# Two-layer trunk: gated FFNs around a mixer of three attention forms

A Trainium2 kernel in Tile, and a series of changes to it. Each change is traced through the code, then its result is given.

Each of the two layers runs `ffn`, `mixer` and `ffn` over 256 tokens of width 1024, with the residual kept transposed in `xT`. `wchunk` loads a weight piece of at most 4 KiB per partition into `raw` and splits it into a high part `hi` (ScalarE) and a low part `lo` (VectorE); TensorE then multiplies high and low parts in three passes into PSUM banks. The mixer joins a forgetting attention, a latent attention with rotary keys and a gated delta rule, whose large intermediates share the `t4` tag of `big`. Most short-lived tiles share the tag `w2` in `wk`, and most statistics and the small per-head gates sit in single buffers of `sm`. The framework derives all waits from tile accesses, and a slot passes on only after every access to its earlier tile.

## The inputs

The reference program's inputs, by name, type and shape:

~~~text
x: float32 [1, 256, 1024]
positions: int32 [1, 256]
ffn1_norm: float32 [2, 1024]
ffn1_w_gu: float32 [2, 1024, 5632]
ffn1_w_down: float32 [2, 2816, 1024]
mix_norm: float32 [2, 1024]
w_in: float32 [2, 1024, 7096]
b_gate: float32 [2, 3072]
fox_b_f: float32 [2, 8]
mla_q_norm: float32 [2, 256]
mla_w_uq: float32 [2, 256, 768]
mla_kv_norm: float32 [2, 128]
mla_w_ukv: float32 [2, 128, 1024]
dn_conv_w: float32 [2, 4, 1536]
dn_a_log: float32 [2, 8]
dn_dt_bias: float32 [2, 8]
dn_o_norm: float32 [2, 64]
w_br_fox: float32 [2, 512, 1024]
w_br_mla: float32 [2, 512, 1024]
w_br_dn: float32 [2, 512, 1024]
w_out: float32 [2, 1024, 1024]
ffn2_norm: float32 [2, 1024]
ffn2_w_gu: float32 [2, 1024, 5632]
ffn2_w_down: float32 [2, 2816, 1024]
final_norm: float32 [1024]
~~~

## The kernel

This version passes the check below.

~~~python
from contextlib import ExitStack
import numpy as np
import concourse.bass as bass
import concourse.tile as tile
from concourse import mybir
from concourse._compat import with_exitstack
F32 = mybir.dt.float32
F32R = mybir.dt.float32r
I32 = mybir.dt.int32
AF = mybir.ActivationFunctionType
ALU = mybir.AluOpType
AX = mybir.AxisListType
PSUM = bass.MemoryType.PSUM
DRAM = bass.MemoryType.DRAM
P = 128
L = 2
T = 256
D = 1024
KD = D // P
DFF = 2816
NF = DFF // P
H = 8
EPS = 1e-6
NEG = -1.0e30
V_N1, V_NM, V_N2, V_BG, V_QN, V_KN, V_CW = 0, 8, 16, 24, 48, 50, 51
NV = 99
C_ID = 0
C_MA = 128
C_MU = C_MA + 384
C_LV = C_MU + 128
C_TRI = C_LV + 6 * 128
C_SEL = C_TRI + 128
C_KR = C_SEL + 2
C_SC = C_KR + 128
NC_ = C_SC + 6
@with_exitstack
def trunk(ctx, tc, x_in, pos_in, cst_in, vec_in, hv_in, onorm_in, fin_in,
          gu1_in, dw1_in, win_in, uq_in, ukv_in, br_in, wo_in, gu2_in, dw2_in, out, dbg=None):
    nc = tc.nc
    dbg = dbg or {}
    def tap(name, ap):
        if name in dbg:
            nc.gpsimd.dma_start(dbg[name], ap)
    pool = lambda name, bufs, **k: ctx.enter_context(tc.tile_pool(name=name, bufs=bufs, **k))
    const = pool("const", 1)
    raws = pool("raw", 4)
    his = pool("hi", 4)
    los = pool("lo", 4)
    xpool = pool("x", 1)
    big = pool("big", 1)
    wk = pool("wk", 2)
    sm = pool("sm", 1)
    vecs = pool("vecs", 1)
    psum_of = {t: pool("p" + t, 2, space=PSUM) for t in "mgac"}
    dram = pool("dram", 2, space=DRAM)
    def bank(tag):
        return psum_of[tag].tile([P, 512], F32, name="bank_" + tag)
    def big4(tag, dt=F32, bufs=None):
        return big.tile([P, 1024], dt, name="t4", bufs=NBIG)
    NBIG, NW2 = 22, 7
    cst = const.tile([P, NC_], F32, name="cst")
    nc.scalar.dma_start(cst, cst_in)
    ident = cst[:, C_ID:C_ID + P]
    attn_mask = cst[:, C_MA:C_MA + 384]
    upper_mask = cst[:, C_MU:C_MU + P]
    level_mask = [cst[:, C_LV + i * P:C_LV + (i + 1) * P] for i in range(6)]
    tri = cst[:, C_TRI:C_TRI + P]
    sel2 = cst[:, C_SEL:C_SEL + 2]
    krsel = cst[0:64, C_KR:C_KR + P]
    invf, phase, sgn, m64a, msign = [cst[:, C_SC + i:C_SC + i + 1] for i in range(5)]
    ones = const.tile([P, P], F32, name="ones")
    nc.gpsimd.memset(ones, 1.0)
    xT = xpool.tile([P, KD, T], F32, name="xT")
    nc.scalar.dma_start(xT, x_in)
    def tt(eng, o, a, b, op):
        eng.tensor_tensor(out=o, in0=a, in1=b, op=op)
    def stt(o, a, s, b, op0, op1):
        nc.vector.scalar_tensor_tensor(out=o, in0=a, scalar=s, in1=b, op0=op0, op1=op1)
    V, G = nc.vector, nc.gpsimd
    def rsqrt(a, shape, tag, tiles=None):
        y, t = tiles or [sm.tile(shape, F32, name=f"rs_{i}{tag}") for i in "yt"]
        V.tensor_scalar(out=y.bitcast(I32), in0=a.bitcast(I32), scalar1=1, scalar2=None,
                        op0=ALU.logical_shift_right)
        V.tensor_scalar(out=y.bitcast(I32), in0=y.bitcast(I32), scalar1=-1.0,
                        scalar2=float(0x5F3759DF), op0=ALU.mult, op1=ALU.add)
        for _ in range(3):
            tt(V, t, y, y, ALU.mult)
            stt(t, t, -0.5, a, ALU.mult, ALU.mult)
            stt(y, t, 1.5, y, ALU.add, ALU.mult)
        return y
    def wchunk(src, kt, cols):
        n = kt * cols
        raw = raws.tile([P, 1024], F32, name="raw")
        hi = his.tile([P, 1024], F32R, name="hi")
        lo = los.tile([P, 1024], F32R, name="lo")
        nc.sync.dma_start(raw[:, :n], src)
        nc.scalar.copy(hi[:, :n], raw[:, :n])
        tt(V, lo[:, :n], raw[:, :n], hi[:, :n].bitcast(F32), ALU.subtract)
        r = lambda t: t[:, :n].rearrange("p (k c) -> p k c", k=kt)
        return r(hi), r(lo)
    def mm_w(ps, w, c0, xs, k0, kt, first, last, ntile=2):
        wh, wl = w
        xh, xl = xs
        for k in range(kt):
            for j in range(ntile):
                o = ps[:, j * T:(j + 1) * T]
                cs = slice(c0 + j * P, c0 + (j + 1) * P)
                st = first and k == 0 and j == 0
                en = last and k == kt - 1 and j == ntile - 1
                nc.tensor.matmul(o, wh[:, k, cs], xh[:, k0 + k, :], start=st, stop=False)
                nc.tensor.matmul(o, wh[:, k, cs], xl[:, k0 + k, :], start=False, stop=False)
                nc.tensor.matmul(o, wl[:, k, cs], xh[:, k0 + k, :], start=False, stop=en)
    def mm_x(ps, w, c0, xs, k0, kt, first, last, cols=256, blks=(0, 1)):
        wh, wl = w
        xh, xl = xs
        for k in range(kt):
            for j, b in enumerate(blks):
                o = ps[:, j * cols:(j + 1) * cols]
                ts = slice(b * P, (b + 1) * P)
                st = first and k == 0 and j == 0
                en = last and k == kt - 1 and j == len(blks) - 1
                nc.tensor.matmul(o, xh[:, k0 + k, ts], wh[:, k, c0:c0 + cols], start=st, stop=False)
                nc.tensor.matmul(o, xh[:, k0 + k, ts], wl[:, k, c0:c0 + cols], start=False, stop=False)
                nc.tensor.matmul(o, xl[:, k0 + k, ts], wh[:, k, c0:c0 + cols], start=False, stop=en)
    def proj_w(ps, src, xs, kt=KD, k0=0, first=True, last=True):
        for q in range(0, kt, 4):
            n = min(4, kt - q)
            w = wchunk(src[:, q * 256:(q + n) * 256], n, 256)
            mm_w(ps, w, 0, xs, k0 + q, n, first and q == 0, last and q + n == kt)
    def proj_x(ps, src, xs, kt=KD):
        for q in range(0, kt, 4):
            n = min(4, kt - q)
            w = wchunk(src[:, q * 256:(q + n) * 256], n, 256)
            mm_x(ps, w, 0, xs, q, n, q == 0, q + n == kt)
    xh = xpool.tile([P, KD, T], F32R, name="xh")
    xl = xpool.tile([P, KD, T], F32R, name="xl")
    def bc2(row):
        return row[:, None, :].broadcast_to([P, 2, T])
    class Norm:
        def __init__(self, gain, split=True):
            self.gain, self.split = gain, split
            self.acc = sm.tile([P, 2, T], F32, name="nacc")
        def feed(self, dp):
            s = slice(2 * dp, 2 * dp + 2)
            if self.split:
                for kt in (2 * dp, 2 * dp + 1):
                    g = self.gain[:, kt:kt + 1]
                    nc.scalar.activation(xh[:, kt, :], xT[:, kt, :], AF.Copy, scale=g)
                    stt(xl[:, kt, :], xT[:, kt, :], g, xh[:, kt, :].bitcast(F32), ALU.mult, ALU.subtract)
            if dp == 0:
                nc.scalar.activation(self.acc, xT[:, s, :], AF.Square)
            else:
                sq = wk.tile([P, 2, T], F32, name="w2", bufs=NW2)
                nc.scalar.activation(sq, xT[:, s, :], AF.Square)
                tt(G, self.acc, self.acc, sq, ALU.add)
        def finish(self, bank_tag):
            ps = bank(bank_tag)
            for j in range(2):
                nc.tensor.matmul(ps[:, 0:T], ones, self.acc[:, j, :], start=(j == 0), stop=(j == 1))
            ss = sm.tile([P, T], F32, name="nss")
            V.tensor_scalar(out=ss, in0=ps[:, 0:T], scalar1=1.0 / D, scalar2=EPS, op0=ALU.mult, op1=ALU.add)
            return rsqrt(ss, [P, T], "n")
    def half(r):
        h = sm.tile([P, T], F32, name="hB")
        V.tensor_scalar(out=h, in0=r, scalar1=0.5, scalar2=None, op0=ALU.mult)
        return h
    TT = const.tile([P, 2, T], F32, name="TT")
    def rope_table():
        posi = big4("t", I32)[:, :T]
        nc.scalar.dma_start(posi, pos_in[None, :].broadcast_to([P, T]))
        pf = big4("t", F32)[:, :T]
        V.tensor_copy(pf, posi)
        ang = big4("t", F32)[:, :T]
        V.tensor_scalar(out=ang, in0=pf, scalar1=invf, scalar2=None, op0=ALU.mult)
        parts = []
        rest = ang
        for i in range(2):
            hr = big4("t", F32R)[:, :T]
            nc.scalar.copy(hr, rest)
            nr = big4("t", F32)[:, :T]
            tt(V, nr, rest, hr.bitcast(F32), ALU.subtract)
            parts.append(hr.bitcast(F32))
            rest = nr
        import math
        inv = 1.0 / (2.0 * math.pi)
        pieces = []
        left = inv
        for _ in range(4):
            m, e = math.frexp(left)
            c = math.ldexp(round(m * 2 ** 12), e - 12)
            pieces.append(c)
            left -= c
        acc = None
        magic = 1.5 * 2.0 ** 23
        for a in parts:
            for c in pieces:
                pr = big4("t", F32)[:, :T]
                V.tensor_scalar(out=pr, in0=a, scalar1=c, scalar2=None, op0=ALU.mult)
                rn = big4("t", F32)[:, :T]
                V.tensor_scalar(out=rn, in0=pr, scalar1=magic, scalar2=None, op0=ALU.add)
                V.tensor_scalar(out=rn, in0=rn, scalar1=-magic, scalar2=None, op0=ALU.add)
                na = big4("t", F32)[:, :T]
                tt(V, na, pr, rn, ALU.subtract)
                if acc is not None:
                    tt(V, na, na, acc, ALU.add)
                acc = na
        V.tensor_scalar(out=acc, in0=acc, scalar1=phase, scalar2=None, op0=ALU.add)
        rn = big4("t", F32)[:, :T]
        V.tensor_scalar(out=rn, in0=acc, scalar1=magic, scalar2=None, op0=ALU.add)
        V.tensor_scalar(out=rn, in0=rn, scalar1=-magic, scalar2=None, op0=ALU.add)
        tt(V, acc, acc, rn, ALU.subtract)
        sn = big4("t", F32)[:, :T]
        nc.scalar.activation(sn, acc, AF.Sin, scale=2.0 * math.pi * (1.0 - 1e-7))
        V.memset(TT, 1.0)
        V.tensor_scalar(out=TT[64:128, 0, :], in0=sn[64:128, :], scalar1=sgn[64:128], scalar2=None, op0=ALU.mult)
        V.tensor_scalar(out=TT[0:64, 1, :], in0=sn[0:64, :], scalar1=sgn[0:64], scalar2=None, op0=ALU.mult)
    def ffn(gu, dw, norm, next_norm):
        aT = []
        rB = hB = None
        for fp in range(NF // 2):
            pp = ("m", "a") if fp % 2 == 0 else ("c", "g")
            psg = bank(pp[0])
            proj_w(psg, gu[2 * fp], (xh, xl))
            if fp == 0:
                rB = norm.finish("a")
                hB = half(rB)
            psu = bank(pp[1])
            proj_w(psu, gu[2 * fp + 1], (xh, xl))
            u = wk.tile([P, 2, T], F32, name="w2", bufs=NW2)
            tt(V, u, psg.rearrange("p (j t) -> p j t", j=2), bc2(hB), ALU.mult)
            th = wk.tile([P, 2, T], F32, name="w2", bufs=NW2)
            nc.scalar.activation(th, u, AF.Tanh)
            stt(u, th, 1.0, u, ALU.add, ALU.mult)
            tt(V, u, u, psu.rearrange("p (j t) -> p j t", j=2), ALU.mult)
            if fp % 2 == 0:
                ah = big4("ah", F32R)
                al = big4("al", F32R)
                aT.append((ah.rearrange("p (k t) -> p k t", k=4), al.rearrange("p (k t) -> p k t", k=4)))
            ah, al = aT[-1]
            js = slice(2 * (fp % 2), 2 * (fp % 2) + 2)
            nc.scalar.copy(ah[:, js, :], u)
            tt(G, al[:, js, :], u, ah[:, js, :].bitcast(F32), ALU.subtract)
        for dp in range(4):
            ps = bank("m" if dp % 2 == 0 else "a")
            for i, a in enumerate(aT):
                kt = min(4, NF - 4 * i)
                proj_w(ps, dw[dp][:, 4 * i * 256:(4 * i + kt) * 256], a, kt, 0, i == 0, 4 * i + kt == NF)
            tmp = wk.tile([P, 2, T], F32, name="w2", bufs=NW2)
            tt(V, tmp, ps.rearrange("p (j t) -> p j t", j=2), bc2(hB), ALU.mult)
            xs = xT[:, 2 * dp:2 * dp + 2, :]
            tt(V, xs, xs, tmp, ALU.add)
            next_norm.feed(dp)
    vec = []
    for l in range(L):
        v = vecs.tile([P, NV], F32, name=f"vec{l}")
        nc.scalar.dma_start(v, vec_in[l])
        vec.append(v)
    fin = const.tile([P, KD], F32, name="fin")
    nc.scalar.dma_start(fin, fin_in)
    def mixer(l, norm, next_norm):
        vl = vec[l]
        xs = (xh, xl)
        win = win_in[l]
        view2 = lambda ps: ps.rearrange("p (j t) -> p j t", j=2)
        def small(shape, name, dt=F32):
            return sm.tile(shape, dt, name=name)
        hv = small([P, 4, 8], "hv")
        nc.scalar.dma_start(hv, hv_in[l][None, :, :].broadcast_to([P, 4, 8]))
        ong = small([P, 64], "ong")
        nc.scalar.dma_start(ong, onorm_in[l][None, :].broadcast_to([P, 64]))
        cwh = small([P, 12, 4], "cwh")
        V.tensor_scalar(out=cwh.rearrange("p a b -> p (a b)"), in0=vl[:, V_CW:V_CW + 48], scalar1=0.5, scalar2=None, op0=ALU.mult)
        bgh = small([P, 24], "bgh")
        V.tensor_scalar(out=bgh, in0=vl[:, V_BG:V_BG + 24], scalar1=0.5, scalar2=None, op0=ALU.mult)
        ps = bank("m")
        proj_w(ps, win[0], xs)
        rB = norm.finish("g")
        ps_r = bank("g")
        for b in range(2):
            nc.tensor.matmul(ps_r[:, b:b + 1], rB[0:1, b * P:(b + 1) * P], ones[0:1, 0:1], start=True, stop=True)
        rcol = small([P, 2], "rcol")
        V.tensor_copy(rcol, ps_r[:, 0:2])
        rcolh = small([P, 2], "rcolh")
        V.tensor_scalar(out=rcolh, in0=ps_r[:, 0:2], scalar1=0.5, scalar2=None, op0=ALU.mult)
        mc = small([P, 2, T], "mc")
        tt(V, mc, view2(ps), bc2(rB), ALU.mult)
        misc, ckv = mc[:, 0, :], mc[:, 1, :]
        tap(f"misc", misc)
        raw = []
        for g in range(3):
            r = big4("dnraw").rearrange("p (m t) -> p m t", m=4)
            for j in range(2):
                ps = bank("m")
                proj_w(ps, win[2 + 2 * g + j], xs)
                tt(V, r[:, 2 * j:2 * j + 2, :], view2(ps), bc2(rB), ALU.mult)
            raw.append(r)
        ps = bank("g")
        for b in range(2):
            nc.tensor.matmul(ps[:, 40 * b:40 * b + 40], misc[64:104, b * P:(b + 1) * P], ident[64:104, 64:104],
                             start=True, stop=True)
        colm = small([P, 2, 40], "colm")
        V.tensor_copy(colm, ps[:, 0:80].rearrange("p (b c) -> p b c", b=2))
        S3 = [P, 2, 16]
        hb16 = hv[:, 0:2, :].rearrange("p a h -> p (a h)")[:, None, :].broadcast_to(S3)
        arg = small(S3, "arg")
        tt(V, arg, colm[:, :, 0:16], hb16, ALU.add)
        V.tensor_scalar(out=arg[:, :, 0:8], in0=arg[:, :, 0:8], scalar1=-1.0, scalar2=None, op0=ALU.mult)
        ab = small(S3, "ab")
        stt(ab, arg, -1.0, arg, ALU.mult, ALU.max)
        ex = small(S3, "ex")
        nc.scalar.activation(ex, ab, AF.Exp, scale=-1.0)
        den = small(S3, "den")
        V.tensor_scalar(out=den, in0=ex, scalar1=2.0, scalar2=None, op0=ALU.add)
        V.reciprocal(out=den, in_=den)
        tt(V, ex, ex, den, ALU.mult)
        z2 = small(S3, "z2")
        tt(V, z2, ex, ex, ALU.mult)
        ser = small(S3, "ser")
        V.tensor_scalar(out=ser, in0=z2, scalar1=2.0 / 19.0, scalar2=2.0 / 17.0, op0=ALU.mult, op1=ALU.add)
        for c in (15, 13, 11, 9, 7, 5, 3, 1):
            tt(V, ser, ser, z2, ALU.mult)
            V.tensor_scalar(out=ser, in0=ser, scalar1=2.0 / c, scalar2=None, op0=ALU.add)
        tt(V, ser, ser, ex, ALU.mult)
        stt(ser, arg, 0.0, ser, ALU.max, ALU.add)
        coef = small([P, 16], "coef")
        nc.scalar.activation(coef, hv[:, 2:4, :].rearrange("p a h -> p (a h)"), AF.Exp)
        lg = small(S3, "lg")
        stt(lg, ser, -1.0, coef[:, None, :].broadcast_to(S3), ALU.mult, ALU.mult)
        beta = small([P, 2, 8], "beta")
        nc.scalar.activation(beta, colm[:, :, 32:40], AF.Tanh, scale=0.5)
        V.tensor_scalar(out=beta, in0=beta, scalar1=0.5, scalar2=0.5, op0=ALU.mult, op1=ALU.add)
        ps = bank("g")
        nc.tensor.matmul(ps[:, 0:16], tri, lg[:, 0, :], start=True, stop=True)
        nc.tensor.matmul(ps[:, 16:32], tri, lg[:, 1, :], start=True, stop=False)
        nc.tensor.matmul(ps[:, 16:24], ones, lg[:, 0, 0:8], start=False, stop=True)
        nc.tensor.matmul(ps[:, 32:40], ones, lg[:, 0, 8:16], start=True, stop=True)
        cum = small([P, 40], "cum")
        V.tensor_copy(cum, ps[:, 0:40])
        ps = bank("g")
        for b in range(2):
            nc.tensor.matmul(ps[0:16, b * P:(b + 1) * P], cum[:, 16 * b:16 * b + 16], ident, start=True, stop=True)
        rows = small([16, T], "rows")
        V.tensor_copy(rows, ps[0:16, 0:T])
        rd = dram.tile([16, T], F32, name="rd")
        nc.sync.dma_start(rd, rows)
        Dm = [big4("dm") for _ in range(2)]
        for i in range(2):
            nc.sync.dma_start(Dm[i].rearrange("p (h t) -> p h t", h=4),
                                rd[8 + 4 * i:12 + 4 * i, :][None, :, :].broadcast_to([P, 4, T]))
        def D_of(h, c):
            return Dm[h // 4][:, (h % 4) * T + c * P:(h % 4) * T + (c + 1) * P]
        for i in range(2):
            d = Dm[i].rearrange("p (h t) -> p h t", t=P)
            tt(G, d, d, upper_mask[:, None, :].broadcast_to([P, 8, P]), ALU.add)
        ngc = small([P, 2, 8], "ngc")
        V.tensor_scalar(out=ngc, in0=cum[:, 0:32].rearrange("p (c x) -> p c x", c=2)[:, :, 8:16], scalar1=-1.0,
                        scalar2=None, op0=ALU.mult)
        for h in range(H):
            for c in range(2):
                d = D_of(h, c)
                nc.scalar.activation(d, d, AF.Exp, bias=ngc[:, c, h:h + 1])
        egc = small([P, 8], "egc")
        nc.scalar.activation(egc, cum[:, 24:32], AF.Exp)
        kdec = small([P, 8], "kdec")
        tt(V, kdec, cum[:, 32:40], cum[:, 8:16], ALU.subtract)
        nc.scalar.activation(kdec, kdec, AF.Exp)
        act = []
        for g in range(3):
            o = big4("dnact").rearrange("p (m t) -> p m t", m=4)
            for m in range(4):
                w = cwh[:, 4 * g + m, :]
                r = raw[g][:, m, :]
                nc.scalar.activation(o[:, m, :], r, AF.Copy, scale=w[:, 3:4])
                for s in (1, 2, 3):
                    stt(o[:, m, s:], r[:, :T - s], w[:, 3 - s:4 - s], o[:, m, s:], ALU.mult, ALU.add)
            t = raw[g]
            nc.scalar.activation(t, o, AF.Tanh)
            stt(o.rearrange("p m t -> p (m t)"), t.rearrange("p m t -> p (m t)"), 1.0,
                o.rearrange("p m t -> p (m t)"), ALU.add, ALU.mult)
            act.append(o)
        kT, qT, vT = act
        ps = bank("g")
        for g in range(2):
            sq = big4("dnsq").rearrange("p (m t) -> p m t", m=4)
            nc.scalar.activation(sq, act[g], AF.Square)
            for c in range(2):
                for p in range(4):
                    nc.tensor.matmul(ps[:, 16 * g + 8 * c + 2 * p:16 * g + 8 * c + 2 * p + 2],
                                     sq[:, p, c * P:(c + 1) * P], sel2, start=True, stop=True)
        ss = small([P, 32], "dnss")
        V.tensor_scalar(out=ss, in0=ps[:, 0:32], scalar1=EPS, scalar2=None, op0=ALU.add)
        rs = rsqrt(ss, [P, 32], "d")
        irk = small([P, 2, 8], "irk")
        tt(V, irk, ss[:, 0:16].rearrange("p (c h) -> p c h", c=2), rs[:, 0:16].rearrange("p (c h) -> p c h", c=2), ALU.mult)
        bk = small([P, 2, 8], "bk")
        rk = rs[:, 0:16].rearrange("p (c h) -> p c h", c=2)
        tt(V, bk, rk, rk, ALU.mult)
        tt(V, bk, bk, beta, ALU.mult)
        rq = small([P, 2, 8], "rq")
        V.tensor_scalar(out=rq, in0=rs[:, 16:32].rearrange("p (c h) -> p c h", c=2), scalar1=0.125, scalar2=None, op0=ALU.mult)
        def heads(ap):
            return ap.rearrange("p (h e) -> p h e", e=64)
        def hb(col, n=8, rows=slice(0, P)):
            r = rows.stop - rows.start
            return col[rows, :, None].broadcast_to([r, n, 64])
        vr = big4("vr").rearrange("p (c f) -> p c f", c=2)
        for c in range(2):
            ps = bank("g")
            for p in range(4):
                nc.tensor.transpose(ps[:, p * P:(p + 1) * P], vT[:, p, c * P:(c + 1) * P], ident)
            tt(V, heads(vr[:, c, :]), heads(ps), hb(irk[:, c, :]), ALU.mult)
        ps = bank("g")
        for p in range(4):
            nc.tensor.transpose(ps[:, p * P:(p + 1) * P], kT[:, p, 0:P], ident)
        kn = wk.tile([P, 512], F32, name="kn", bufs=1)
        nc.scalar.copy(kn, ps)
        Nm, Qm, Um = {}, {}, {}
        four = lambda t: t.rearrange("p (h i) -> p h i", h=4)
        lv = lambda n: level_mask[n][:, None, :].broadcast_to([P, 4, P])
        idb = ident[:, None, :].broadcast_to([P, 4, P])
        gd = {}
        for c in range(2):
            cs = slice(c * P, (c + 1) * P)
            for par in range(2):
                rs_ = slice(64 * par, 64 * par + 64)
                if par == 0:
                    nq, ut = [big4("nq") for _ in range(2)], [big4("ut") for _ in range(2)]
                Nm[c, par] = four(nq[0][:, 512 * par:512 * par + 512])
                Qm[c, par] = four(nq[1][:, 512 * par:512 * par + 512])
                Um[c, par] = four(ut[0][:, 512 * par:512 * par + 512])
                gd[c, par] = four(ut[1][:, 512 * par:512 * par + 512])
                psG = four(bank("g"))
                for p in range(4):
                    nc.tensor.matmul(psG[:, p, :], kT[rs_, p, cs], kT[rs_, p, cs], start=True, stop=True)
                for p in range(4):
                    h = 2 * p + par
                    stt(Nm[c, par][:, p, :], psG[:, p, :], bk[:, c, h:h + 1], D_of(h, c), ALU.mult, ALU.mult)
                psQ = four(bank("g"))
                for p in range(4):
                    nc.tensor.matmul(psQ[:, p, :], kT[rs_, p, cs], qT[rs_, p, cs], start=True, stop=True)
                for p in range(4):
                    tt(V, Qm[c, par][:, p, :], psQ[:, p, :], D_of(2 * p + par, c), ALU.mult)
        groups = [(c, par) for c in range(2) for par in range(2)]
        for k in groups:
            tt(G, Um[k], Nm[k], lv(0), ALU.mult)
            tt(G, Um[k], idb, Um[k], ALU.subtract)
            V.transpose(gd[k].rearrange("p h i -> p (h i)"), Um[k].rearrange("p h i -> p (h i)"))
        for n in range(1, 6):
            for k in groups:
                psB = four(bank("g"))
                for p in range(4):
                    nc.tensor.matmul(psB[:, p, :], Nm[k][:, p, :], gd[k][:, p, :], start=True, stop=True)
                B = wk.tile([P, 4, P], F32, name="w2", bufs=NW2)
                tt(V, B, psB, lv(n), ALU.mult)
                psU = four(bank("g"))
                for p in range(4):
                    nc.tensor.matmul(psU[:, p, :], B[:, p, :], Um[k][:, p, :], start=True, stop=True)
                tt(V, Um[k], Um[k], psU, ALU.subtract)
                if n < 5:
                    V.transpose(gd[k].rearrange("p h i -> p (h i)"), Um[k].rearrange("p h i -> p (h i)"))
        odn = big4("odn").rearrange("p (c f) -> p c f", c=2)
        lo64, hi64 = slice(0, 64), slice(64, P)
        tmpE = None
        for c in range(2):
            R = vr[:, c, :]
            if c == 1:
                tmpE = big4("tmpE").rearrange("p (a f) -> p a f", a=2)
                for par in range(2):
                    rs_ = slice(64 * par, 64 * par + 64)
                    ps = bank("g")
                    for p in range(4):
                        nc.tensor.matmul(ps[:, p * 64:p * 64 + 64], kT[rs_, p, P:T], St[rs_, p * 64:p * 64 + 64],
                                         start=True, stop=True)
                        nc.tensor.matmul(ps[:, 256 + p * 64:256 + p * 64 + 64], qT[rs_, p, P:T],
                                         St[rs_, p * 64:p * 64 + 64], start=True, stop=True)
                    e4 = egc.rearrange("p (a b) -> p b a", b=2)[:, par, :, None].broadcast_to([P, 4, 64])
                    for j in range(2):
                        te = tmpE[:, j, :].rearrange("p (a b e) -> p b a e", b=2, e=64)[:, par]
                        tt(V, te, heads(ps[:, 256 * j:256 * j + 256]), e4, ALU.mult)
                tt(V, R, R, tmpE[:, 0, :], ALU.subtract)
            W = wk.tile([P, 512], F32, name="w2", bufs=NW2)
            Y = wk.tile([P, 512], F32, name="w2", bufs=NW2)
            hs = lambda h: slice(h * 64, h * 64 + 64)
            psY = bank("g")
            for h in range(H):
                nc.tensor.matmul(psY[lo64, hs(h)], Um[c, h % 2][lo64, h // 2, lo64], R[lo64, hs(h)], start=True, stop=True)
            nc.scalar.copy(Y[lo64, :], psY[lo64, :])
            tt(V, heads(W[lo64, :]), heads(psY[lo64, :]), hb(bk[:, c, :], rows=lo64), ALU.mult)
            psZ = bank("g")
            for h in range(H):
                nc.tensor.matmul(psZ[hi64, hs(h)], Nm[c, h % 2][lo64, h // 2, hi64], Y[lo64, hs(h)], start=True, stop=True)
            tt(V, Y[hi64, :], R[hi64, :], psZ[hi64, :], ALU.subtract)
            psX = bank("g")
            for h in range(H):
                nc.tensor.matmul(psX[hi64, hs(h)], Um[c, h % 2][hi64, h // 2, hi64], Y[hi64, hs(h)], start=True, stop=True)
            tt(V, heads(W[hi64, :]), heads(psX[hi64, :]), hb(bk[:, c, :], rows=hi64), ALU.mult)
            if c == 0:
                Wk = wk.tile([P, 512], F32, name="w2", bufs=NW2)
                tt(V, heads(Wk), heads(W), hb(kdec), ALU.mult)
                psS = bank("g")
                St = small([P, 256], "St")
                for par in range(2):
                    rs_ = slice(64 * par, 64 * par + 64)
                    for p in range(4):
                        h = 2 * p + par
                        nc.tensor.matmul(psS[rs_, p * 64:p * 64 + 64], kn[:, hs(h)], Wk[:, hs(h)], start=True, stop=True)
                V.tensor_copy(St, psS[:, 0:256])
            psO = bank("g")
            for h in range(H):
                nc.tensor.matmul(psO[:, hs(h)], Qm[c, h % 2][:, h // 2, :], W[:, hs(h)], start=True, stop=True)
            o = odn[:, c, :]
            if c == 0:
                nc.scalar.copy(o, psO)
            else:
                tt(V, o, tmpE[:, 1, :], psO, ALU.add)
            sq = wk.tile([P, 512], F32, name="w2", bufs=NW2)
            nc.scalar.activation(sq, o, AF.Square)
            s2 = small([P, 8], "s2")
            V.tensor_reduce(out=s2, in_=heads(sq), axis=AX.X, op=ALU.add)
            for _ in range(2):
                tt(V, s2, s2, rq[:, c, :], ALU.mult)
            V.tensor_scalar(out=s2, in0=s2, scalar1=1.0 / 64.0, scalar2=EPS, op0=ALU.mult, op1=ALU.add)
            f = rsqrt(s2, [P, 8], "o")
            tt(V, f, f, rq[:, c, :], ALU.mult)
            tt(V, heads(o), heads(o), hb(f), ALU.mult)
        fq = big4("fq").rearrange("p (m t) -> p m t", m=4)
        fk = big4("fk").rearrange("p (m t) -> p m t", m=4)
        fv = big4("fv").rearrange("p (b f) -> p b f", b=2)
        for p in range(4):
            ps = bank("m")
            proj_w(ps, win[8 + p], xs)
            v2 = view2(ps)
            tt(V, fq[:, p, :], v2[:, 0, :], rB, ALU.mult)
            tt(V, fk[:, p, :], v2[:, 1, :], rB, ALU.mult)
        for j in range(2):
            ps = bank("m")
            proj_x(ps, win[12 + j], xs)
            for b in range(2):
                nc.scalar.activation(fv[:, b, 256 * j:256 * j + 256], ps[:, 256 * b:256 * b + 256], AF.Copy,
                                     scale=rcol[:, b:b + 1])
        cc = []
        for i in range(4):
            t = big4("cc")[:, 0:768].rearrange("p (h s t) -> p h s t", h=2, s=3)
            src = rd[2 * i:2 * i + 2, :].rearrange("h (s t) -> h s t", s=2)[None, :, :, :]
            nc.sync.dma_start(t[:, :, 1:3, :], src.broadcast_to([P, 2, 2, P]))
            nc.sync.dma_start(t[:, :, 0, :], src[:, :, 0, :].broadcast_to([P, 2, P]))
            for s in (0, 2):
                tt(G, t[:, :, s, :], t[:, :, s, :], attn_mask[:, 0:P][:, None, :].broadcast_to([P, 2, P]), ALU.add)
            cc.append(t.rearrange("p h s t -> p h (s t)"))
        def attention(o, qf, kf, v, scale, minus):
            acc = [bank("c") for _ in range(2)]
            sums = small([P, 2, 8], "asum")
            for h in range(H):
                psL = bank("a")
                q, k = qf(h), kf(h)
                nc.tensor.matmul(psL[:, 0:P], q[:, 0:P], k[:, 0:P], start=True, stop=True)
                nc.tensor.matmul(psL[:, P:3 * P], q[:, P:T], k, start=True, stop=True)
                lgn = wk.tile([P, 384], F32, name="lgn")
                stt(lgn, psL[:, 0:384], -scale, minus(h), ALU.mult, ALU.add)
                mn = wk.tile([P, 3], F32, name="mn")
                V.tensor_reduce(out=mn, in_=lgn.rearrange("p (s t) -> p s t", s=3), axis=AX.X, op=ALU.min)
                tt(V, mn[:, 1:2], mn[:, 1:2], mn[:, 2:3], ALU.min)
                nc.scalar.activation(lgn[:, 0:P], lgn[:, 0:P], AF.Exp, scale=-1.0, bias=mn[:, 0:1],
                                     accum_out=sums[:, 0, h:h + 1])
                nc.scalar.activation(lgn[:, P:384], lgn[:, P:384], AF.Exp, scale=-1.0, bias=mn[:, 1:2],
                                     accum_out=sums[:, 1, h:h + 1])
                psT = bank("a")
                for s in range(3):
                    nc.tensor.transpose(psT[:, s * P:(s + 1) * P], lgn[:, s * P:(s + 1) * P], ident)
                pt = wk.tile([P, 384], F32, name="pt")
                nc.scalar.copy(pt, psT[:, 0:384])
                cs = slice(64 * h, 64 * h + 64)
                nc.tensor.matmul(acc[0][:, cs], pt[:, 0:P], v[:, 0, cs], start=True, stop=True)
                nc.tensor.matmul(acc[1][:, cs], pt[:, P:T], v[:, 0, cs], start=True, stop=False)
                nc.tensor.matmul(acc[1][:, cs], pt[:, T:384], v[:, 1, cs], start=False, stop=True)
            V.reciprocal(out=sums, in_=sums)
            for b in range(2):
                tt(V, heads(o[:, b, :]), heads(acc[b]), hb(sums[:, b, :]), ALU.mult)
        ofox = big4("ofox").rearrange("p (b f) -> p b f", b=2)
        attention(ofox, lambda h: fq[64 * (h % 2):64 * (h % 2) + 64, h // 2, :],
                  lambda h: fk[64 * (h % 2):64 * (h % 2) + 64, h // 2, :], fv, 0.125,
                  lambda h: cc[h // 2][:, h % 2, :])
        tap("ofox", ofox)
        ps = bank("m")
        proj_w(ps, win[1], xs)
        cqsl = big4("cqsl").rearrange("p (a b t) -> p a b t", a=2, b=2)
        cq, sl = cqsl[:, 0], cqsl[:, 1]
        tt(V, cq, view2(ps), bc2(rB), ALU.mult)
        lat = big4("lat", F32R).rearrange("p (a b t) -> p a b t", a=2, b=2)
        cqh, cql = lat[:, 0], lat[:, 1]
        ckh = wk.tile([P, 1, T], F32R, name="ckh", bufs=1)
        ckl = wk.tile([P, 1, T], F32R, name="ckl", bufs=1)
        for j in range(3):
            a, hi, lo = (cq[:, j, :], cqh[:, j, :], cql[:, j, :]) if j < 2 else (ckv, ckh[:, 0, :], ckl[:, 0, :])
            g = vl[:, V_QN + j:V_QN + j + 1]
            nc.scalar.activation(hi, a, AF.Copy, scale=g)
            stt(lo, a, g, hi.bitcast(F32), ALU.mult, ALU.subtract)
        sql = big4("sql").rearrange("p (a t) -> p a t", a=4)
        nc.scalar.activation(sql[:, 0:2, :], cq, AF.Square)
        nc.scalar.activation(sql[:, 2, :], ckv, AF.Square)
        ps = bank("a")
        nc.tensor.matmul(ps[:, 0:T], ones, sql[:, 0, :], start=True, stop=False)
        nc.tensor.matmul(ps[:, 0:T], ones, sql[:, 1, :], start=False, stop=True)
        nc.tensor.matmul(ps[:, T:512], ones, sql[:, 2, :], start=True, stop=True)
        V.tensor_scalar(out=sl[:, 0, :], in0=ps[:, 0:T], scalar1=1.0 / 256, scalar2=EPS, op0=ALU.mult, op1=ALU.add)
        V.tensor_scalar(out=sl[:, 1, :], in0=ps[:, T:512], scalar1=1.0 / 128, scalar2=EPS, op0=ALU.mult, op1=ALU.add)
        rlt = big4("rlt")
        rl = rsqrt(sl.rearrange("p a t -> p (a t)"), None, "l", (rlt[:, 0:512], rlt[:, 512:1024])).rearrange("p (a t) -> p a t", a=2)
        ps = bank("a")
        for b in range(2):
            nc.tensor.matmul(ps[:, b:b + 1], rl[0:1, 1, b * P:(b + 1) * P], ones[0:1, 0:1], start=True, stop=True)
        rck = small([P, 2], "rck")
        V.tensor_copy(rck, ps[:, 0:2])
        qf = [big4("qf").rearrange("p (h t) -> p h t", h=4) for _ in range(2)]
        kf = [big4("kf").rearrange("p (h t) -> p h t", h=4) for _ in range(2)]
        mv = big4("mv").rearrange("p (b f) -> p b f", b=2)
        tr = wk.tile([P, 512], F32, name="w2", bufs=NW2)[0:64, 0:T]
        tt(V, tr, misc[0:64, :], TT[0:64, 1, :], ALU.mult)
        ps = bank("a")
        nc.tensor.matmul(ps[:, 0:T], krsel, tr, start=True, stop=True)
        for i in range(2):
            nc.scalar.copy(kf[i][64:P, 0::2, :], ps[64:P, None, 0:T].broadcast_to([64, 2, T]))
            nc.scalar.copy(kf[i][0:64, 1::2, :], ps[0:64, None, 0:T].broadcast_to([64, 2, T]))
        mulq = wk.tile([P, 2, T], F32, name="w2", bufs=NW2)
        tt(V, mulq, TT, bc2(rl[:, 0, :]), ALU.mult)
        wu = [wchunk(uq_in[l][:, 1024 * k:1024 * k + 1024], 1, 1024) for k in range(2)]
        for p in range(4):
            ps = bank("m")
            for k in range(2):
                mm_w(ps, wu[k], 256 * p, (cqh, cql), k, 1, k == 0, k == 1)
            tt(V, qf[p // 2][:, 2 * (p % 2):2 * (p % 2) + 2, :], view2(ps), mulq, ALU.mult)
        wu = wchunk(ukv_in[l], 1, 1024)
        for g in range(2):
            ps = bank("m")
            mm_w(ps, wu, 256 * g, (ckh, ckl), 0, 1, True, True)
            for j in range(2):
                for par in range(2):
                    r = slice(64 * par, 64 * par + 64)
                    tt(V, kf[g][r, 2 * j + par, :], ps[r, j * T:(j + 1) * T], rl[r, 1, :], ALU.mult)
        for b in range(2):
            ps = bank("m")
            mm_x(ps, wu, 512, (ckh, ckl), 0, 1, True, True, cols=512, blks=(b,))
            nc.scalar.activation(mv[:, b, :], ps, AF.Copy, scale=rck[:, b:b + 1])
        omla = big4("omla").rearrange("p (b f) -> p b f", b=2)
        attention(omla, lambda h: qf[h // 4][:, h % 4, :], lambda h: kf[h // 4][:, h % 4, :], mv, 96.0 ** -0.5,
                  lambda h: attn_mask)
        tap("omla", omla)
        zt = big4("zt").rearrange("p (b f) -> p b f", b=2)
        for j in range(2):
            ps = bank("m")
            proj_x(ps, win[14 + j], xs)
            for b in range(2):
                nc.scalar.activation(zt[:, b, 256 * j:256 * j + 256], ps[:, 256 * b:256 * b + 256], AF.Copy,
                                     scale=rcolh[:, b:b + 1])
        for b in range(2):
            th = wk.tile([P, 512], F32, name="w2", bufs=NW2)
            nc.scalar.activation(th, zt[:, b, :], AF.Tanh)
            stt(zt[:, b, :], th, 1.0, zt[:, b, :], ALU.add, ALU.mult)
            tt(G, heads(zt[:, b, :]), heads(zt[:, b, :]), ong[:, None, :].broadcast_to([P, 8, 64]), ALU.mult)
            tt(G, odn[:, b, :], odn[:, b, :], zt[:, b, :], ALU.mult)
        tap("odn", odn)
        y = [big4("y").rearrange("p (m t) -> p m t", m=4) for _ in range(2)]
        for i, o in enumerate((ofox, omla, odn)):
            oh = big4("oh", F32R).rearrange("p (k t) -> p k t", k=4)
            ol = big4("ol", F32R).rearrange("p (k t) -> p k t", k=4)
            for kp in range(2):
                ps = bank("a")
                for j in range(2):
                    k = 2 * kp + j
                    for b in range(2):
                        nc.tensor.transpose(ps[:, j * T + b * P:j * T + (b + 1) * P], o[:, b, k * P:(k + 1) * P], ident)
                s = slice(2 * kp, 2 * kp + 2)
                nc.scalar.copy(oh[:, s, :], view2(ps))
                tt(V, ol[:, s, :], view2(ps), oh[:, s, :].bitcast(F32), ALU.subtract)
            for m in range(4):
                psg = bank("m")
                proj_w(psg, win[16 + 4 * i + m], xs)
                gt = wk.tile([P, 2, T], F32, name="w2", bufs=NW2)
                tt(V, gt, view2(psg), bc2(rB), ALU.mult)
                for j in range(2):
                    c = 8 * i + 2 * m + j
                    nc.scalar.activation(gt[:, j, :], gt[:, j, :], AF.Tanh, scale=0.5, bias=bgh[:, c:c + 1])
                psb = bank("c")
                proj_w(psb, br_in[l, i, m], (oh, ol), kt=4)
                ys = y[m // 2][:, 2 * (m % 2):2 * (m % 2) + 2, :]
                if i == 0:
                    stt(ys, gt, 1.0, view2(psb), ALU.add, ALU.mult)
                else:
                    stt(gt, gt, 1.0, view2(psb), ALU.add, ALU.mult)
                    tt(G, ys, ys, gt, ALU.add)
        yh = [big4("yh", F32R).rearrange("p (m t) -> p m t", m=4) for _ in range(2)]
        yl = [big4("yl", F32R).rearrange("p (m t) -> p m t", m=4) for _ in range(2)]
        for m in range(4):
            s = slice(2 * (m % 2), 2 * (m % 2) + 2)
            nc.scalar.copy(yh[m // 2][:, s, :], y[m // 2][:, s, :])
            tt(G, yl[m // 2][:, s, :], y[m // 2][:, s, :], yh[m // 2][:, s, :].bitcast(F32), ALU.subtract)
        for dp in range(4):
            ps = bank("m")
            for i in range(2):
                proj_w(ps, wo_in[l, dp][:, 1024 * i:1024 * i + 1024], (yh[i], yl[i]), 4, 0, i == 0, i == 1)
            xsl = xT[:, 2 * dp:2 * dp + 2, :]
            stt(xsl, view2(ps), 0.5, xsl, ALU.mult, ALU.add)
            next_norm.feed(dp)
    n = Norm(vec[0][:, V_N1:V_N1 + KD])
    for dp in range(4):
        n.feed(dp)
    rope_table()
    tap("TT", TT)
    for l in range(L):
        nm = Norm(vec[l][:, V_NM:V_NM + KD])
        ffn(gu1_in[l], dw1_in[l], n, nm)
        tap(f"x1_{l}", xT)
        n2 = Norm(vec[l][:, V_N2:V_N2 + KD])
        mixer(l, nm, n2)
        tap(f"x2_{l}", xT)
        if l + 1 < L:
            n = Norm(vec[l + 1][:, V_N1:V_N1 + KD])
        else:
            n = Norm(None, split=False)
        ffn(gu2_in[l], dw2_in[l], n2, n)
        tap(f"x3_{l}", xT)
    rB = n.finish("g")
    for dp in range(4):
        o = wk.tile([P, 2, T], F32, name="w2", bufs=NW2)
        for j in range(2):
            kt = 2 * dp + j
            stt(o[:, j, :], xT[:, kt, :], fin[:, kt:kt + 1], rB, ALU.mult, ALU.mult)
        (nc.sync if dp % 2 == 0 else nc.scalar).dma_start(out[:, 2 * dp:2 * dp + 2, :], o)
def _chunks(w, cols):
    k, n = w.shape
    return np.ascontiguousarray(
        w.reshape(k // P, P, n // cols, cols).transpose(2, 1, 0, 3)).reshape(n // cols, P, (k // P) * cols)
def _cols(v):
    return v.reshape(-1, P).T
def _win_order():
    z = -1
    misc = np.full(P, z)
    kr = 1928 + np.arange(32)
    misc[0:32] = kr
    misc[32:64] = np.concatenate([kr[16:], kr[:16]])
    misc[64:72] = 1536 + np.arange(8)
    misc[72:80] = 4016 + np.arange(8)
    misc[96:104] = 4008 + np.arange(8)
    cols = [misc, 1800 + np.arange(128), 1544 + np.arange(256),
            2472 + np.arange(512), 1960 + np.arange(512), 2984 + np.arange(512)]
    for p in range(4):
        cols += [0 + 128 * p + np.arange(128), 512 + 128 * p + np.arange(128)]
    cols += [1024 + np.arange(512), 3496 + np.arange(512), 4024 + np.arange(3072)]
    return np.concatenate(cols)
def _uq_order():
    cols = []
    for h in range(H):
        b = 96 * h
        nope = b + np.arange(64)
        r = b + 64 + np.arange(32)
        rs = np.concatenate([r[16:], r[:16]])
        cols += [nope, r, rs] if h % 2 == 0 else [r, rs, nope]
    return np.concatenate(cols)
def _ukv_order():
    k = [128 * h + np.arange(64) for h in range(H)]
    v = [128 * h + 64 + np.arange(64) for h in range(H)]
    return np.concatenate(k + v)
def _constants():
    c = np.zeros((P, NC_), np.float32)
    i = np.arange(P)
    c[:, C_ID:C_ID + P] = np.eye(P)
    low = np.where(i[None, :] <= i[:, None], 0.0, -NEG)
    c[:, C_MA:C_MA + P] = low
    c[:, C_MA + 256:C_MA + 384] = low
    c[:, C_MU:C_MU + P] = np.where(i[None, :] >= i[:, None], 0.0, NEG)
    for n in range(6):
        s = 1 << n
        bi, bj = i[:, None] // s, i[None, :] // s
        m = (bi % 2 == 1) & (bj == bi - 1)
        m = m.T if n == 0 else m
        c[:, C_LV + n * P:C_LV + (n + 1) * P] = m
    c[:, C_TRI:C_TRI + P] = i[None, :] >= i[:, None]
    c[:64, C_SEL] = 1.0
    c[64:, C_SEL + 1] = 1.0
    for m in range(P):
        c[m % 32, C_KR + m] = 1.0
        c[32 + m % 32, C_KR + m] = 1.0
    half = 16
    invf = (np.float32(10000.0) ** (-np.arange(half, dtype=np.float32) / np.float32(half))).astype(np.float32)
    c[:, C_SC] = invf[i % 16]
    c[:, C_SC + 1] = np.where((i // 32) % 2 == 0, 0.25, 0.0)
    c[:, C_SC + 2] = np.where(((i // 32) % 2 == 1) & ((i % 32) < 16), -1.0, 1.0)
    return c
_OUTS = [((P, KD, T), "float32")]
def _pack(a):
    g = {k: np.asarray(v) for k, v in a.items()}
    f = {}
    f["x"] = np.ascontiguousarray(g["x"].reshape(T, KD, P).transpose(2, 1, 0))
    f["pos"] = np.ascontiguousarray(g["positions"].reshape(T))
    f["cst"] = _constants()
    vec = np.zeros((L, P, NV), np.float32)
    for l in range(L):
        vec[l, :, V_N1:V_N1 + 8] = _cols(g["ffn1_norm"][l])
        vec[l, :, V_NM:V_NM + 8] = _cols(g["mix_norm"][l])
        vec[l, :, V_N2:V_N2 + 8] = _cols(g["ffn2_norm"][l])
        vec[l, :, V_BG:V_BG + 24] = _cols(g["b_gate"][l])
        vec[l, :, V_QN:V_QN + 2] = _cols(g["mla_q_norm"][l])
        vec[l, :, V_KN:V_KN + 1] = _cols(g["mla_kv_norm"][l])
        cw = g["dn_conv_w"][l]
        cw = np.concatenate([cw[:, 512:1024], cw[:, 0:512], cw[:, 1024:1536]], axis=1)
        vec[l, :, V_CW:V_CW + 48] = cw.T.reshape(12, P, 4).transpose(1, 0, 2).reshape(P, 48)
    f["vec"] = vec
    z8 = np.zeros((L, H), np.float32)
    f["hv"] = np.stack([g["fox_b_f"], g["dn_dt_bias"], z8, g["dn_a_log"]], axis=1)
    f["onorm"] = np.ascontiguousarray(g["dn_o_norm"])
    f["fin"] = np.ascontiguousarray(_cols(g["final_norm"]))
    worder = _win_order()
    for s in ("1", "2"):
        gu = g[f"ffn{s}_w_gu"]
        w = np.stack([gu[:, :, :DFF].reshape(L, D, NF // 2, 1, 256), gu[:, :, DFF:].reshape(L, D, NF // 2, 1, 256)],
                     axis=3).reshape(L, D, 2 * DFF)
        f["gu" + s] = np.stack([_chunks(w[l], 256) for l in range(L)])
        f["dw" + s] = np.stack([_chunks(g[f"ffn{s}_w_down"][l], 256) for l in range(L)])
    win = np.zeros((L, D, len(worder)), np.float32)
    win[:, :, worder >= 0] = g["w_in"][:, :, worder[worder >= 0]]
    f["win"] = np.stack([_chunks(win[l], 256) for l in range(L)])
    f["uq"] = np.stack([_chunks(g["mla_w_uq"][l][:, _uq_order()], 1024)[0] for l in range(L)])
    f["ukv"] = np.stack([_chunks(g["mla_w_ukv"][l][:, _ukv_order()], 1024)[0] for l in range(L)])
    f["br"] = np.stack([np.stack([_chunks(g[b][l], 256) for b in ("w_br_fox", "w_br_mla", "w_br_dn")])
                        for l in range(L)])
    f["wo"] = np.stack([_chunks(g["w_out"][l], 256) for l in range(L)])
    order = ["x", "pos", "cst", "vec", "hv", "onorm", "fin", "gu1", "dw1", "win", "uq", "ukv", "br", "wo", "gu2", "dw2"]
    return {k: f[k] for k in order}
def kernel(**inputs):
    import concourse.bacc as bacc
    from concourse.bass_utils import run_bass_kernel_spmd
    nc = bacc.Bacc("TRN2", target_bir_lowering=False, num_devices=1)
    arrays, args = {}, []
    for name, a in _pack(inputs).items():
        arrays[f"in_{name}_dram"] = a
        args.append(nc.dram_tensor(f"in_{name}_dram", a.shape, mybir.dt.from_np(a.dtype), kind="ExternalInput").ap())
    for i, (shape, dtype) in enumerate(_OUTS):
        args.append(nc.dram_tensor(f"out_{i}_dram", shape, mybir.dt.from_np(np.dtype(dtype)),
                                   kind="ExternalOutput").ap())
    with tile.TileContext(nc) as tc:
        trunk(tc, *args)
    r = run_bass_kernel_spmd(nc, [arrays], core_ids=[0])
    got = np.asarray(r.results[0]["out_0_dram"])
    return np.ascontiguousarray(got.transpose(2, 1, 0).reshape(1, T, D))
~~~

## The check

Each version is built for the chip and then run in the instruction-level simulator with its race detector on. The run must end, and the outputs must be finite and agree with the reference within bounds. A version can fail by a data race (a PSUM bank conflict among them), a semaphore race, a deadlock, NaN or inf, wrong values, a read of memory that it has not written, or a refusal by the build. The simulator fills memory that was never written with NaN and refuses most reads of bytes that still belong to an earlier tile. Tile gives a tile its slot at its first write; tiles of one tag take their slots in the order in which the code first writes them, while other ready work may be reordered; a deadlock over slots is found when the kernel is built.

## Change 1, to the kernel above

~~~diff
--- before.py
+++ after.py
@@ -43,7 +43,7 @@
             nc.gpsimd.dma_start(dbg[name], ap)
     pool = lambda name, bufs, **k: ctx.enter_context(tc.tile_pool(name=name, bufs=bufs, **k))
     const = pool("const", 1)
-    raws = pool("raw", 4)
+    raws = pool("raw", 5)
     his = pool("hi", 4)
     los = pool("lo", 4)
     xpool = pool("x", 1)
~~~

The change raises the `raw` weight-staging pool from four buffers to five and leaves the `hi` and `lo` pools at four. Two things are to be checked: whether all pools together still fit in a partition of SBUF with one more 4 KiB slot, and whether each `raw` slot is refilled by `nc.sync.dma_start` only after the copy and the subtraction in `wchunk` have read it.

`raws = pool("raw", 5)` holds five `[P, 1024]` F32 tiles of 4,096 bytes per partition, 20,480 bytes; `hi` and `lo` keep 16,384 each. With tiles padded to 32 bytes, `const` takes 9,280, `x` 24,576, `big` 22 × 4,096 = 90,112 and `wk` 24,640. These sum to 201,856 bytes.

The Trainium skill's page "SBUF — State Buffer" gives a partition 224 KiB less 16 KiB of descriptor scratch, 212,992 bytes, so at most 11,136 are left when `sm` is placed. In `sm`, `nacc` and `mc` take 2,048 each, `rs_yn`, `rs_tn`, `nss`, `hB`, `rows` and `St` 1,024 each, and the small tiles 3,136 together. That is 13,376 bytes, at least 2,240 more than remain.

A `raw` tile is read only by `nc.scalar.copy(hi[:, :n], raw[:, :n])` and by the `ALU.subtract` into `lo`. Its slot is released after both, so the sixth `nc.sync.dma_start` waits for them and the refill order holds. The pools still do not fit, and the build cannot place `sm`.

Verdict: the build refuses it.

Result: the version was refused by the build.

~~~text
ValueError: Not enough space for pool "sm" with 13.0625 kb per partition, max_allocated=0 in MemoryType.SB. There was 10.71875 kb per partition left
  Pool allocated at kernel.py:44
  line 841, in kernel: trunk(tc, *args)
~~~

## Change 2, to the kernel above

~~~diff
--- before.py
+++ after.py
@@ -57,7 +57,7 @@
         return psum_of[tag].tile([P, 512], F32, name="bank_" + tag)
     def big4(tag, dt=F32, bufs=None):
         return big.tile([P, 1024], dt, name="t4", bufs=NBIG)
-    NBIG, NW2 = 22, 7
+    NBIG, NW2 = 24, 7
     cst = const.tile([P, NC_], F32, name="cst")
     nc.scalar.dma_start(cst, cst_in)
     ident = cst[:, C_ID:C_ID + P]
~~~

The change raises `NBIG`, the number of slots shared by all `t4` tiles from `big4`, from 22 to 24. Two things are to be checked: whether the `big` pool with two more 4 KiB slots fits in a partition of SBUF beside the other pools, and whether every `t4` tile in `mixer` is last read before its slot passes to a later one under the new rotation.

`return big.tile([P, 1024], dt, name="t4", bufs=NBIG)` makes every slot 4,096 bytes per partition, so 24 slots take 98,304. Before `sm` the code opens `const` with 9,280 bytes, `raw`, `hi` and `lo` with 49,152 together, `x` with 24,576, and after `big` comes `wk` with 24,640. The sum is 205,952.

The Trainium skill's page "SBUF — State Buffer" leaves 208 KiB of a partition after the descriptor scratch, 212,992 bytes, so `sm` is offered at most 7,040. Its tiles `nacc` and `mc` need 2,048 each and `rs_yn`, `rs_tn`, `nss`, `hB`, `rows` and `St` 1,024 each. These eight alone are 10,240 bytes, and the small tiles add 3,136.

In `mixer` a `t4` slot changes hands only after every access to its tile: `Dm` is held until the last `D_of` read, `vT` until the transposes that fill `vr`. Two more slots shorten no lifetime, so the rotation is safe. The space is not there, and the build stops at `sm`.

Verdict: the build refuses it.

Result: the version was refused by the build.

~~~text
ValueError: Not enough space for pool "sm" with 13.0625 kb per partition, max_allocated=0 in MemoryType.SB. There was 6.71875 kb per partition left
  Pool allocated at kernel.py:44
  line 841, in kernel: trunk(tc, *args)
~~~

## Change 3, to the kernel above

~~~diff
--- before.py
+++ after.py
@@ -43,9 +43,9 @@
             nc.gpsimd.dma_start(dbg[name], ap)
     pool = lambda name, bufs, **k: ctx.enter_context(tc.tile_pool(name=name, bufs=bufs, **k))
     const = pool("const", 1)
-    raws = pool("raw", 4)
-    his = pool("hi", 4)
-    los = pool("lo", 4)
+    raws = pool("raw", 3)
+    his = pool("hi", 3)
+    los = pool("lo", 3)
     xpool = pool("x", 1)
     big = pool("big", 1)
     wk = pool("wk", 2)
@@ -57,7 +57,7 @@
         return psum_of[tag].tile([P, 512], F32, name="bank_" + tag)
     def big4(tag, dt=F32, bufs=None):
         return big.tile([P, 1024], dt, name="t4", bufs=NBIG)
-    NBIG, NW2 = 22, 7
+    NBIG, NW2 = 25, 7
     cst = const.tile([P, NC_], F32, name="cst")
     nc.scalar.dma_start(cst, cst_in)
     ident = cst[:, C_ID:C_ID + P]
~~~

The change cuts the `raw`, `hi` and `lo` pools from four buffers to three and raises `NBIG` from 22 to 25. Two things are to be checked: whether the slots removed from the weight pools pay for those added to `big` within a partition of SBUF, and whether three `hi` and `lo` slots cover the chunks held at once, including the two in `wu`.

`raw`, `hi` and `lo` each give up one slot of 4,096 bytes per partition, 12,288 in all, and `NBIG` going from 22 to 25 adds 3 × 4,096 = 12,288. The pools now take `const` 9,280, weights 36,864, `x` 24,576, `big` 102,400, `wk` 24,640, `sm` 13,376 and `vecs` 832. The sum is 211,968 bytes, the same as in the kernel above, which builds, and below the 212,992 left by 224 KiB less the 16 KiB scratch. All pools fit.

In `proj_w` and `proj_x` each chunk is read by its own `mm_w` or `mm_x` before the next `wchunk` call. The list `wu` holds two chunks while the four `mm_w` rounds read them, and no `wchunk` stands inside that loop. The following `wu = wchunk(ukv_in[l], 1, 1024)` can take the third slot of `hi` and `lo`.

So at most two chunks are live at any line. First writes follow code order, and the earliest pending one always finds a slot or waits only on accesses coded before it. No refill can overtake those reads.

Verdict: it passes the check.

Result: the version passed the check.

## Change 4, to the kernel above

~~~diff
--- before.py
+++ after.py
@@ -57,7 +57,7 @@
         return psum_of[tag].tile([P, 512], F32, name="bank_" + tag)
     def big4(tag, dt=F32, bufs=None):
         return big.tile([P, 1024], dt, name="t4", bufs=NBIG)
-    NBIG, NW2 = 22, 7
+    NBIG, NW2 = 25, 7
     cst = const.tile([P, NC_], F32, name="cst")
     nc.scalar.dma_start(cst, cst_in)
     ident = cst[:, C_ID:C_ID + P]
~~~

The change raises `NBIG`, the slot count of the shared `t4` tag, from 22 to 25 and alters no other pool. Two things are to be checked: whether `mixer` and `ffn` release `t4` tiles in an order that lets every later first write obtain a slot, and whether three further 4 KiB slots fit in a partition of SBUF beside the remaining pools.

In `ffn`, `ah` and `al` are made for each even `fp` of eleven, six pairs, so 12 `t4` tiles are live when the down projection starts. In `mixer` the most, counted from the `tile()` calls, is 13: `kT`, `qT`, `vr`, two `Dm` tiles and eight from `nq` and `ut`. Tiles of the tag are first written in code order and each is released after its last access, so 25 slots cover every later first write without a circle.

The pools opened before `sm` are `const` with 9,280 bytes per partition, `raw`, `hi` and `lo` with 49,152, `x` with 24,576, `big` with 25 × 4,096 = 102,400, and `wk` with 24,640. They sum to 210,048. A partition offers at most 212,992 bytes by the Trainium skill's page "SBUF — State Buffer", 224 KiB less 16 KiB of scratch.

That leaves at most 2,944 bytes for `sm`, whose `nacc` and `mc` alone need 2 × 2,048 = 4,096 and whose tiles total 13,376. The build cannot place `sm`.

Verdict: the build refuses it.

Result: the version was refused by the build.

~~~text
ValueError: Not enough space for pool "sm" with 13.0625 kb per partition, max_allocated=0 in MemoryType.SB. There was 2.71875 kb per partition left
  Pool allocated at kernel.py:44
  line 841, in kernel: trunk(tc, *args)
~~~

## Change 5, to the kernel above

~~~diff
--- before.py
+++ after.py
@@ -450,7 +450,7 @@
                 psB = four(bank("g"))
                 for p in range(4):
                     nc.tensor.matmul(psB[:, p, :], Nm[k][:, p, :], gd[k][:, p, :], start=True, stop=True)
-                B = wk.tile([P, 4, P], F32, name="w2", bufs=NW2)
+                B = wk.tile([P, 4, P], F32, name="w2", bufs=5)
                 tt(V, B, psB, lv(n), ALU.mult)
                 psU = four(bank("g"))
                 for p in range(4):
@@ -464,7 +464,7 @@
         for c in range(2):
             R = vr[:, c, :]
             if c == 1:
-                tmpE = big4("tmpE").rearrange("p (a f) -> p a f", a=2)
+                tmpE = wk.tile([P, 2, 512], F32, name="tmpE", bufs=1)
                 for par in range(2):
                     rs_ = slice(64 * par, 64 * par + 64)
                     ps = bank("g")
~~~

The change requests `B` under tag `w2` with `bufs=5` instead of `NW2`, and moves `tmpE` from `big4` to its own single-buffer tile in `wk`. Two things are to be checked: whether the `w2` tag keeps enough slots for its live tiles when its calls state different `bufs`, and whether the new `tmpE` buffer fits in SBUF beside the unchanged `big` pool.

`wk` hands out tiles named `w2` in `Norm.feed`, `ffn`, `mixer` and the final output loop, all but `B` with `bufs=NW2`, which is 7. The name is the tag, and a tag owns one set of slots, which all its tiles share. `sq` in `Norm.feed` requests the first such tile at `dp == 1` with 7, then `u`, `th` and `tmp` of `ffn` do the same. The first `mixer` call reaches `n = 1` and the first group, and `B = wk.tile([P, 4, P], F32, name="w2", bufs=5)` asks for the same tag with 5. One set cannot have both 7 and 5 slots, so the build refuses this call.

`tmpE = wk.tile([P, 2, 512], F32, name="tmpE", bufs=1)` adds 4,096 bytes per partition, while `big` keeps its 22 slots. The pools came to 211,968 of at most 212,992 usable bytes, so 216,064 would be a second fault. It is met later: the line stands after `B`, and a pool can be laid out only once all its tiles are requested. The conflict at `B` ends the build.

Verdict: the build refuses it.

Result: the version was refused by the build.

~~~text
AssertionError: In a pool, same tags must have the same bufs, align_bytes and offset, but bufs 5 != 7 or align_bytes 32 != 32 or offset None != None for w2
  line 841, in kernel: trunk(tc, *args)
  line 714, in trunk: mixer(l, nm, n2)
  line 453, in mixer: B = wk.tile([P, 4, P], F32, name="w2", bufs=5)
~~~

## Change 6, on top of change 3

~~~diff
--- before.py
+++ after.py
@@ -57,7 +57,7 @@
         return psum_of[tag].tile([P, 512], F32, name="bank_" + tag)
     def big4(tag, dt=F32, bufs=None):
         return big.tile([P, 1024], dt, name="t4", bufs=NBIG)
-    NBIG, NW2 = 25, 7
+    NBIG, NW2 = 22, 7
     cst = const.tile([P, NC_], F32, name="cst")
     nc.scalar.dma_start(cst, cst_in)
     ident = cst[:, C_ID:C_ID + P]
~~~

The change lowers `NBIG` from 25 to 22 while the `raw`, `hi` and `lo` pools stay at three buffers. Two things are to be checked: whether 22 slots cover the `t4` tiles alive together at the fullest point of `mixer`, and whether three weight slots per pool let `wchunk` proceed while both chunks in `wu` are held, without a circular wait.

Counted from their `tile()` calls, which can only overstate the slots held, live `t4` tiles are most numerous in the delta-rule part of `mixer`. When `c = 1` requests its `nq` and `ut`, eight such tiles exist, beside `kT`, `qT`, `vr` and two `Dm` tiles: 13. `vT` was last read by the transposes into `vr`, and the `dnraw` and `dnsq` tiles ended earlier. Later `odn` and `tmpE` come after the last reads of the two `Dm` tiles, so the count stays at or below 13. `ffn` holds six `ah`/`al` pairs, 12. All stay below 22 slots.

A `raw` tile is finished inside its own `wchunk`. `hi` and `lo` hold one chunk in `proj_w` and `proj_x`, and two while `wu` feeds the four `mm_w` rounds, where no `wchunk` is called; three slots exceed both.

First writes of a tag follow code order, so a waiting first write depends only on accesses coded before it, and the earliest pending instruction always has a slot. No circle can close. Space falls by 3 × 4,096 bytes per partition from the 211,968 of the version it starts from, to 199,680 of about 212,800.

Verdict: it passes the check.

Result: the version passed the check.
